# Moving the weight sums of the CZ and GC pair products from a VectorE add to accumulating DMAs on the GpSimd queue

A Trainium2 kernel in raw Bass, reviewed for correctness before it was run.

## The reference

~~~python
import jax, jax.numpy as jnp
from jax import lax
import numpy as np
D_MODEL = 1024
BATCH = 1
SEQ = 512
DEPTH = 1
DEC_BATCH = 8
DEC_SEQ = 1
PAST_LEN = 4096
PAGE_SIZE = 128
CHUNK_A = 128
A_WIDTH = D_MODEL
A_HEADS = 8
A_HEAD_DIM = A_WIDTH // A_HEADS
B_HEADS = 4
B_KEY_DIM = D_MODEL // 2
B_VAL_DIM = D_MODEL
B_HK = B_KEY_DIM // B_HEADS
B_HV = B_VAL_DIM // B_HEADS
GATE_RANK = 16
GATE_NORMALIZER = 16.0
CHUNK_B = 64
N_MEM = 256
C_HEADS = 4
C_WIDTH = D_MODEL
C_HD = C_WIDTH // C_HEADS
N_BRANCH = 3
EPS = 1e-6
IN_SIZES = (A_WIDTH, A_WIDTH, A_WIDTH, B_KEY_DIM, B_KEY_DIM, B_VAL_DIM, GATE_RANK,
            B_VAL_DIM, C_WIDTH, C_WIDTH, N_BRANCH * D_MODEL)
IN_COLS = sum(IN_SIZES)
kernel_name = "gated_parallel_gmlp_gla_memxattn_step"
def rmsnorm(x, g):
    xf = x.astype(jnp.float32)
    y = xf * lax.rsqrt(jnp.mean(xf * xf, axis=-1, keepdims=True) + EPS)
    return (y * g.astype(jnp.float32)).astype(x.dtype)
def layernorm(x, g, b):
    xf = x.astype(jnp.float32)
    mu = jnp.mean(xf, axis=-1, keepdims=True)
    var = jnp.mean(jnp.square(xf - mu), axis=-1, keepdims=True)
    y = (xf - mu) * lax.rsqrt(var + EPS)
    return (y * g.astype(jnp.float32) + b.astype(jnp.float32)).astype(x.dtype)
def split_proj(h, w_in):
    offs = np.cumsum(IN_SIZES)[:-1].tolist()
    return jnp.split(h @ w_in, offs, axis=-1)
def spatial_mix(vn, w_s, b_s, n_pos):
    wm = jnp.tril(w_s[:, :n_pos, :n_pos])
    s = jnp.einsum('hts,bnshc->bnthc', wm, vn)
    return s + b_s[:, :n_pos].T[:, :, None].astype(s.dtype)
def gla_prep(b_q, b_k, b_v, b_gd, w_g_up, b_g):
    lead = b_q.shape[:-1]
    f32 = jnp.float32
    q = b_q.astype(f32).reshape(*lead, B_HEADS, B_HK) * (B_HK ** -0.5)
    k = b_k.astype(f32).reshape(*lead, B_HEADS, B_HK)
    v = b_v.astype(f32).reshape(*lead, B_HEADS, B_HV)
    glog = jax.nn.log_sigmoid((b_gd @ w_g_up + b_g).astype(f32)) / GATE_NORMALIZER
    return q, k, v, glog.reshape(*lead, B_HEADS, B_HK)
def gla_chunked(q, k, v, g):
    Bn, T, H, K = q.shape
    V = v.shape[-1]
    n = T // CHUNK_B
    rs = lambda a: a.reshape(Bn, n, CHUNK_B, H, a.shape[-1])
    q, k, v, g = rs(q), rs(k), rs(v), rs(g)
    bcum = jnp.cumsum(g, axis=2)
    q_dec = q * jnp.exp(bcum)
    k_dec = k * jnp.exp(-bcum)
    mask = jnp.tril(jnp.ones((CHUNK_B, CHUNK_B), dtype=bool))
    scores = jnp.where(mask, jnp.einsum('bnchk,bnjhk->bnhcj', q_dec, k_dec), 0.0)
    o_intra = jnp.einsum('bnhcj,bnjhv->bnchv', scores, v)
    b_last = bcum[:, :, -1]
    chunk_kv = jnp.einsum('bnchk,bnchv->bnhkv', k * jnp.exp(b_last[:, :, None] - bcum), v)
    def step(S, xs):
        qd, bl, kv = xs
        o_inter = jnp.einsum('bchk,bhkv->bchv', qd, S)
        return jnp.exp(bl)[..., None] * S + kv, o_inter
    S0 = jnp.zeros((Bn, H, K, V), jnp.float32)
    S_fin, o_inter = lax.scan(step, S0, (jnp.moveaxis(q_dec, 1, 0), jnp.moveaxis(b_last, 1, 0),
                                         jnp.moveaxis(chunk_kv, 1, 0)))
    o = o_intra + jnp.moveaxis(o_inter, 0, 1)
    return o.reshape(Bn, T, H, V), S_fin
def gla_recurrent(q, k, v, g, S0):
    def step(S, xs):
        qt, kt, vt, gt = xs
        S = jnp.exp(gt)[..., None] * S + kt[..., None] * vt[..., None, :]
        return S, jnp.einsum('bhk,bhkv->bhv', qt, S)
    S, o = lax.scan(step, S0.astype(jnp.float32),
                    (jnp.moveaxis(q, 1, 0), jnp.moveaxis(k, 1, 0), jnp.moveaxis(v, 1, 0), jnp.moveaxis(g, 1, 0)))
    return jnp.moveaxis(o, 0, 1), S
def gla_out(o, gn_g, b_z, dtype):
    lead = o.shape[:-2]
    on = rmsnorm(o, gn_g).reshape(*lead, B_VAL_DIM).astype(dtype)
    return on * jax.nn.silu(b_z)
def mem_kv(mem, g_mem, w_mem_kv):
    kv = rmsnorm(mem, g_mem) @ w_mem_kv
    mk, mv = jnp.split(kv, 2, axis=-1)
    Bn = mem.shape[0]
    return mk.reshape(Bn, N_MEM, C_HEADS, C_HD), mv.reshape(Bn, N_MEM, C_HEADS, C_HD)
def cross_attn(c_q, mk, mv):
    lead = c_q.shape[:-1]
    q = c_q.reshape(*lead, C_HEADS, C_HD)
    s = jnp.einsum('bthd,bmhd->bhtm', q, mk).astype(jnp.float32) * (C_HD ** -0.5)
    p = jax.nn.softmax(s, axis=-1).astype(mv.dtype)
    return jnp.einsum('bhtm,bmhd->bthd', p, mv).reshape(*lead, C_WIDTH)
def merge(gate_logits, b_gate, outs, w_branch, w_out):
    lead = gate_logits.shape[:-1]
    gates = jax.nn.sigmoid(gate_logits + b_gate).reshape(*lead, N_BRANCH, D_MODEL)
    br = jnp.stack(outs, axis=-2)
    proj = jnp.einsum('btic,icd->btid', br, w_branch)
    return jnp.sum(gates * proj, axis=-2) @ w_out
def layer_prompt(x, mem, l, p):
    (g_norm, w_in, b_gate, w_s, b_s, ln_v_g, ln_v_b, w_g_up, b_g, gn_g,
     g_mem, w_mem_kv, w_branch, w_out) = p
    Bn, T, _ = x.shape
    h = rmsnorm(x, g_norm[l])
    a_u, a_v, a_z, b_q, b_k, b_v, b_gd, b_z, c_q, c_z, gl = split_proj(h, w_in[l])
    a_u, a_v = jax.nn.gelu(a_u), jax.nn.gelu(a_v)
    vn = layernorm(a_v, ln_v_g[l], ln_v_b[l]).reshape(Bn, T // CHUNK_A, CHUNK_A, A_HEADS, A_HEAD_DIM)
    s = spatial_mix(vn, w_s[l], b_s[l], CHUNK_A).reshape(Bn, T, A_WIDTH)
    out_a = a_u * s * jax.nn.silu(a_z)
    q, k, v, g = gla_prep(b_q, b_k, b_v, b_gd, w_g_up[l], b_g[l])
    o, S = gla_chunked(q, k, v, g)
    out_b = gla_out(o, gn_g[l], b_z, x.dtype)
    mk, mv = mem_kv(mem, g_mem[l], w_mem_kv[l])
    out_c = cross_attn(c_q, mk, mv) * jax.nn.silu(c_z)
    x = x + merge(gl, b_gate[l], (out_a, out_b, out_c), w_branch[l], w_out[l])
    return x, S, mk, mv
def layer_sample(x, S0, mk, mv, l, p):
    (g_norm, w_in, b_gate, w_s, b_s, ln_v_g, ln_v_b, w_g_up, b_g, gn_g,
     g_mem, w_mem_kv, w_branch, w_out) = p
    Bn, T, _ = x.shape
    h = rmsnorm(x, g_norm[l])
    a_u, a_v, a_z, b_q, b_k, b_v, b_gd, b_z, c_q, c_z, gl = split_proj(h, w_in[l])
    a_u, a_v = jax.nn.gelu(a_u), jax.nn.gelu(a_v)
    vn = layernorm(a_v, ln_v_g[l], ln_v_b[l]).reshape(Bn, T, A_HEADS, A_HEAD_DIM)
    s = spatial_mix(vn[:, None], w_s[l], b_s[l], T)[:, 0].reshape(Bn, T, A_WIDTH)
    out_a = a_u * s * jax.nn.silu(a_z)
    q, k, v, g = gla_prep(b_q, b_k, b_v, b_gd, w_g_up[l], b_g[l])
    o, S = gla_recurrent(q, k, v, g, S0)
    out_b = gla_out(o, gn_g[l], b_z, x.dtype)
    out_c = cross_attn(c_q, mk, mv) * jax.nn.silu(c_z)
    x = x + merge(gl, b_gate[l], (out_a, out_b, out_c), w_branch[l], w_out[l])
    return x, S, vn
def setup_inputs(seed: int = 0) -> dict:
    key = jax.random.key(seed)
    ks = jax.random.split(key, 24)
    f32 = jnp.float32
    nrm = lambda k, shape, sc: jax.random.normal(k, shape, f32) * sc
    return {
        "x_prompt": nrm(ks[0], (BATCH, SEQ, D_MODEL), 1.0),
        "x_sample": nrm(ks[1], (DEC_BATCH, DEC_SEQ, D_MODEL), 1.0),
        "state_gla": nrm(ks[2], (DEPTH, DEC_BATCH, B_HEADS, B_HK, B_HV), 0.5),
        "cache_mem_k": nrm(ks[3], (DEPTH, DEC_BATCH, N_MEM, C_HEADS, C_HD), 1.0),
        "cache_mem_v": nrm(ks[4], (DEPTH, DEC_BATCH, N_MEM, C_HEADS, C_HD), 1.0),
        "mem_prompt": nrm(ks[5], (BATCH, N_MEM, D_MODEL), 1.0),
        "g_norm": 1.0 + nrm(ks[6], (DEPTH, D_MODEL), 0.05),
        "w_in": nrm(ks[7], (DEPTH, D_MODEL, IN_COLS), D_MODEL ** -0.5),
        "b_gate": nrm(ks[8], (DEPTH, N_BRANCH * D_MODEL), 0.1),
        "w_s": nrm(ks[9], (DEPTH, A_HEADS, CHUNK_A, CHUNK_A), CHUNK_A ** -0.5),
        "b_s": 1.0 + nrm(ks[10], (DEPTH, A_HEADS, CHUNK_A), 0.1),
        "ln_v_g": 1.0 + nrm(ks[11], (DEPTH, A_WIDTH), 0.05),
        "ln_v_b": nrm(ks[12], (DEPTH, A_WIDTH), 0.05),
        "w_g_up": nrm(ks[13], (DEPTH, GATE_RANK, B_KEY_DIM), GATE_RANK ** -0.5),
        "b_g": nrm(ks[14], (DEPTH, B_KEY_DIM), 0.1),
        "gn_g": 1.0 + nrm(ks[15], (DEPTH, B_HV), 0.05),
        "g_mem": 1.0 + nrm(ks[16], (DEPTH, D_MODEL), 0.05),
        "w_mem_kv": nrm(ks[17], (DEPTH, D_MODEL, 2 * C_WIDTH), D_MODEL ** -0.5),
        "w_branch": nrm(ks[18], (DEPTH, N_BRANCH, A_WIDTH, D_MODEL), A_WIDTH ** -0.5),
        "w_out": nrm(ks[19], (DEPTH, D_MODEL, D_MODEL), D_MODEL ** -0.5),
        "g_final": 1.0 + nrm(ks[20], (D_MODEL,), 0.05),
    }
def reference(x_prompt, x_sample, state_gla, cache_mem_k, cache_mem_v, mem_prompt,
              g_norm, w_in, b_gate, w_s, b_s, ln_v_g, ln_v_b, w_g_up, b_g, gn_g,
              g_mem, w_mem_kv, w_branch, w_out, g_final):
    p = (g_norm, w_in, b_gate, w_s, b_s, ln_v_g, ln_v_b, w_g_up, b_g, gn_g,
         g_mem, w_mem_kv, w_branch, w_out)
    xp, xs = x_prompt, x_sample
    gla_p, mk_p, mv_p, gla_s, v_s = [], [], [], [], []
    for l in range(DEPTH):
        xp, S_p, mk, mv = layer_prompt(xp, mem_prompt, l, p)
        gla_p.append(S_p)
        mk_p.append(mk)
        mv_p.append(mv)
        xs, S_s, vn = layer_sample(xs, state_gla[l], cache_mem_k[l], cache_mem_v[l], l, p)
        gla_s.append(S_s)
        v_s.append(vn)
    y_prompt = rmsnorm(xp, g_final)
    y_sample = rmsnorm(xs, g_final)
    state_gla_prompt = jnp.stack(gla_p).astype(x_prompt.dtype)
    cache_mem_k_prompt = jnp.stack(mk_p)
    cache_mem_v_prompt = jnp.stack(mv_p)
    state_gla_sample = jnp.stack(gla_s).astype(x_sample.dtype)
    state_gmlp_v_sample = jnp.stack(v_s)
    return (y_prompt, y_sample, state_gla_prompt, cache_mem_k_prompt, cache_mem_v_prompt,
            state_gla_sample, state_gmlp_v_sample)
_drawn_inputs = setup_inputs
def setup_inputs(seed=0):
    import zlib
    import numpy as np
    out = dict(_drawn_inputs(seed))
    spreads = {}
    factors = {'b_gate': 3.911, 'b_s': 2.957, 'gn_g': 4.042, 'cache_mem_k': 3.839, 'cache_mem_v': 3.033}
    for name, (base, spread) in spreads.items():
        noise = np.random.default_rng([zlib.crc32(name.encode()), seed]).standard_normal(out[name].shape)
        drawn = base * np.exp(spread * noise) if base else spread * noise
        out[name] = __import__('jax').numpy.asarray(drawn.astype(out[name].dtype))
    for name, factor in factors.items():
        out[name] = (out[name] * factor).astype(out[name].dtype)
    return out
~~~

## The kernel before

This version passed the check below.

Parts that the change does not touch are left out, as marked.

~~~python
from contextlib import ExitStack
import concourse.bass as bass
from concourse import mybir
ALU = mybir.AluOpType
ACT = mybir.ActivationFunctionType
F32 = mybir.dt.float32
F32R = mybir.dt.float32r
AX_X = mybir.AxisListType.X
P = 128
D = 1024
KT = D // P
T = 512
NT = T // P
B = 8
TT = T + B
HALF = TT // 2
MEM = 256
MT = MEM // P
BH, BK, BV = 4, 128, 256
CH = 4
CD = 256
AH = 8
RANK = 16
SUB = 64
EPS = 1e-6
Q_SCALE = BK ** -0.5
C_SCALE = CD ** -0.5
TRI = 1.0 / 16.0
O_AU, O_AV, O_AZ = 0, D, 2 * D
O_QK = 3 * D
O_BV = O_QK + D
O_GD = O_BV + D
O_BZ = O_GD + RANK
O_CQ = O_BZ + D
O_CZ = O_CQ + D
O_GA = O_CZ + D
O_GB = O_GA + D
O_GC = O_GB + D
NAMES = ["QK", "K", "V", "BV", "BZ", "CQ", "GB", "AZ", "PB", "AV", "AU", "GA", "PA", "CZ", "GC", "PC", "OUT"]
BLK = {n: i for i, n in enumerate(NAMES)}
NTILES = KT * len(NAMES)
HX = 2 * P
X_A, X_S, X_B, X_M = 0, KT, 1 + KT, 1 + 2 * KT
X_T = 4
TR = {n: KT * i for i, n in enumerate(["K", "BV", "AV"])}
ST = {n: KT * i for i, n in enumerate(["PB", "AU", "PA", "PC"])}
HALVED = ("BV", "AV")
BEHIND = [NAMES[BLK[n] + 1] for n in HALVED]
FAST = ("CZ", "GC")
BEFORE = NAMES[BLK[FAST[0]] - 1]
PAIRS = 4 * len(FAST)
FIRST_TILE = KT * BLK[FAST[0]]
UNIT = {"A11": 0, "S2": 1, "S3": 2, "S1": 3, "A12": 4, "S4": 5, "A22": 6}
ORDER = [("P1", 0), ("P5", 0), ("P2", 0), ("P6", 0), ("P1", 1), ("P7", 0), ("P4", 0), ("P6", 1), ("P5", 1), ("P7", 1), ("P2", 1)]
# ... lines 55 to 57 left out
IRREGULAR = {"QK", "K", "V", "BV", "BZ", "CQ", "GB", "AZ", "PB", "AV", "AU", "GA", "PA", "CZ", "GC"}
# ... lines 59 to 71 left out
def bass_gated_parallel_step(nc, x_prompt, x_sample, state_gla, cache_mem_k, cache_mem_v,
# ... lines 73 to 76 left out
    scr_kT = nc.dram_tensor("scr_kT", [P, KT, MEM], F32, kind="Internal").ap()
    scr_qT = nc.dram_tensor("scr_qT", [P, KT, T], F32, kind="Internal").ap()
    scr_v = nc.dram_tensor("scr_v", [B, D], F32, kind="Internal").ap()
    scr_q = nc.dram_tensor("scr_q", [B, D], F32, kind="Internal").ap()
    scr_a = nc.dram_tensor("scr_a", [B, D], F32, kind="Internal").ap()
# ... lines 82 to 92 left out
    with ExitStack() as ctx:
        def sb(name, shape, dt=F32):
            return ctx.enter_context(nc.sbuf_tensor(name, shape, dt))
        def overlay(*layouts):
            out = []
            for n, layout in enumerate(layouts):
                own = ExitStack()
                out.append([own.enter_context(nc.sbuf_tensor(*t)) for t in layout])
# ... lines 101 to 106 left out
        def sem(name):
            if name not in sems:
                sems[name] = ctx.enter_context(nc.semaphore(name))
# ... lines 110 to 114 left out
        KH = KT // 2
# ... lines 116 to 225 left out
        mm = ctx.enter_context(nc.psum_tensor("mm", [P, 2, 2, 512], F32))
        p45 = ctx.enter_context(nc.psum_tensor("p45", [P, 2, 512], F32))
        p67 = ctx.enter_context(nc.psum_tensor("p67", [P, 2, 512], F32))
# ... lines 229 to 246 left out
        T_ORDER = ("T2", "T4", "T1", "T3")
# ... lines 248 to 255 left out
        def unit_of(buf, unit, q):
            s = slot(unit, q)
            return buf[:, KH * s:KH * s + KH, :]
        def raw_part(q, unit):
            r = raw[:, q % 2]
            k0, c0 = {"A11": (0, 0), "S3": (0, 0), "A21": (0, 1), "S1": (0, 1), "A12": (1, 0), "S4": (1, 0), "A22": (1, 1)}[unit]
            return r[:, KH * k0:KH * k0 + KH, c0 * P:(c0 + 1) * P]
        def both(buf, one, q):
            s = slot(one, q)
            return buf[:, KH * s:KH * s + 2 * KH, :].rearrange("p (a k) c -> p a k c", a=2)
        def raw_both(q, row):
            return raw[:, q % 2, KH * row:KH * row + KH, :].rearrange("p k (a c) -> p a k c", a=2)
        def bank(i):
# ... lines 269 to 300 left out
        def _(sp):
            for n in range(2):
                sp.dma_start(x0_in[:, n, :], x_prompt[0, n * P:(n + 1) * P, :]).then_inc(sem(f"x_loaded{n}"), 16)
            w_src = source["QK"].rearrange("(k p) c -> p k c", p=P)
            sp.dma_start(raw[:, 0, :, 0:P], w_src[:, :, 0:P]).then_inc(sem("w_first"), 16)
            sp.dma_start(raw[:, 0, :, P:2 * P], w_src[:, :, P:2 * P]).then_inc(w_loaded[0], 16)
            sp.dma_start(raw[:, 1], w_src[:, :, 2 * P:4 * P]).then_inc(w_loaded[1], 16)
            x_src = x_prompt[0, HX:T, :].rearrange("(n p) d -> p n d", p=P)
            sp.dma_start(x0_in[:, 2:4, :], x_src).then_inc(sem("x_loaded2"), 16)
            sp.dma_start(mem_in, mem_prompt[0].rearrange("(n p) d -> p n d", p=P)).then_inc(sem("mem_loaded"), 16)
            for name in NAMES:
                def body(it, g):
                    for s in range(2):
                        wait(sp, split_done, g + 2 * s - 2)
                        src = source[name][:, bass.ds(it * 512 + 256 * s, 256)]
                        sp.dma_start(raw[:, s], src.rearrange("(k p) c -> p k c", p=P)).then_inc(w_loaded[s], 16)
                if name == "QK":
                    body(1, 4)
# ... lines 319 to 339 left out
        def _(pool):
# ... lines 341 to 403 left out
                load_q(b)
            pool.wait_ge(stage_used, ST["PB"] + KT)
            for i in range(B * MT):
                b = (i + 1) // 2
                if i >= 4:
                    pool.wait_ge(sem("dsc_done"), CH * (i - 3))
                if i % 2 == 1 and 3 <= b < B:
                    load_q(b)
                src = cache_mem_k[0, i // 2].rearrange("(n p) h d -> p n (h d)", p=P)[:, i % 2, :]
                pool.dma_start(kc[:, i % 4], src).then_inc(sem(f"ring_loaded{i % 4}"), 16)
            pool.wait_ge(sem("rows_up"), 3)
            pool.dma_start(in_pieces(scr_a), rows8).then_inc(sem("rows_stored"), 16)
            pool.wait_ge(sem("rows_stored"), 48)
            pool.dma_start(stok[:, :], scr_a).then_inc(sem("as_loaded"), 16)
            pool.wait_ge(sem("dsc_done"), CH * B * MT)
            pool.dma_start(lng, ln_v_g[0:1, :].broadcast_to([P, D])).then_inc(sem("a_loaded"), 16)
            pool.dma_start(lnb, ln_v_b[0:1, :].broadcast_to([P, D])).then_inc(sem("a_loaded"), 16)
            pool.dma_start(bs_bc.rearrange("p h t -> p (h t)"), b_s.rearrange("l h t -> l (h t)").broadcast_to([P, D])).then_inc(sem("a_loaded"), 16)
            pool.dma_start(ws_raw, w_s[0].rearrange("h t s -> t h s")).then_inc(sem("ws_loaded"), 16)
            pool.wait_ge(sem("vns_ready"), 1)
            pool.dma_start(vn_sample.rearrange("l b t h c -> (l b t) (h c)"), stok[:, :]).then_inc(sem("vns_stored"), 16)
            pool.wait_ge(sem("vns_stored"), 16)
            pool.dma_start(v_rows, vn_sample.rearrange("l b t h c -> (l b t h) c")).then_inc(sem("as_loaded"), 16)
            def load_v(i):
                g, m, j = i // 8, i // 4 % 2, i % 4
                src = cache_mem_v[0, 4 * g + j].rearrange("(n p) h d -> p n (h d)", p=P)[:, m, :]
                loaded = sem("vc_first_loaded") if i < 2 else sem(f"ring_loaded{(i - 2) % 4}")
                pool.dma_start(v_slots[i], src).then_inc(loaded, 16)
            pool.wait_ge(sem("vn_ready"), NT)
            pool.wait_ge(sem("vns_ready"), 1)
            load_v(0)
            load_v(1)
            pool.wait_ge(sem("mix_done"), AH)
            for i in range(2, B * MT):
                if i >= 6:
                    pool.wait_ge(sem("dpv_done"), i - 3)
                load_v(i)
            pool.wait_ge(sem("mix_lo"), AH)
            for n in range(2):
                pool.wait_ge(spilled["K"][n], 16 * KT // 2)
                pool.wait_ge(spilled["CQ"][n], 16 * KT // 2)
            pool.wait_ge(sem("kv_stored"), 32)
            for h in range(CH):
                if h >= 1:
                    pool.wait_ge(sem("ap_lo"), 3 * h)
                pool.dma_start(q_raw, scr_qT[:, 2 * h:2 * h + 2, :]).then_inc(sem("att_loaded"), 16)
                pool.dma_start(k_raw, scr_kT[:, 2 * h:2 * h + 2, :]).then_inc(sem("att_loaded"), 16)
                pool.dma_start(v_raw, v_prompt[0, 0].rearrange("(n p) h d -> p n h d", p=P)[:, :, h, :]).then_inc(sem("att_loaded"), 16)
            pool.wait_ge(sem("oc_lo"), CH + 1)
            pool.wait_ge(prod_done, first("GC") + KT)
            pool.dma_start(x_in, x_prompt[0].rearrange("(n p) d -> p n d", p=P)).then_inc(sem("end_loaded"), 16)
            pool.dma_start(gf_bc, g_final.rearrange("(a d) -> a d", a=1).broadcast_to([P, D])).then_inc(sem("end_loaded"), 16)
            pool.wait_ge(sem("merged"), 2 * KT)
            pool.wait_ge(sem("m_hi"), KT)
            pool.wait_ge(sem("m_lo"), KT)
            pool.dma_start(xs_in, x_sample.rearrange("b t d -> (b t) d")).then_inc(sem("end_loaded"), 16)
        @block.scalar
        def _(act):
            A = nc.scalar.activation
            steps = [0]
            def link(*instructions):
                for ins in instructions:
                    ins.then_inc(sem("act_link"), 1)
                steps[0] += len(instructions)
                act.wait_ge(sem("act_link"), steps[0])
            def hi(t, j, pair_loads, paired=False):
                if isinstance(t, int) and t >= NTILES:
                    return
                act.wait_ge(sem("w_first") if isinstance(t, int) and t == 0 else w_loaded[j // 2], pair_loads)
                wait(act, prod_done, t - 2 if paired else t - 3)
                A(w_hi[:, j], raw[:, j // 2, :, (j % 2) * P:(j % 2 + 1) * P], ACT.Copy).then_inc(hi_ready, 1)
            def square(rows, out, col):
                n = rows.shape[0]
                return A(out, rows, ACT.Square, accum_out=ssq[0:n, col:col + 1])
            def mem_squares():
                act.wait_ge(sem("mem_loaded"), 16)
                link(square(mem_in[:, 0, :], junk, 5))
                act.wait_ge(sem("x_sq"), 3)
                A(rstd[:, 5:5 + MT], ssq[:, 5:5 + MT], ACT.Sqrt, scale=1.0 / D, bias=eps_col[:, :]).then_inc(sem("rt_x"), 1)
            def mem_hi_part(k):
                act.wait_ge(sem("xT_done"), X_M + k + 1)
                A(x_hi[:, k, 0:MEM], x_bank(X_M + k), ACT.Copy, scale=gm1[:, k:k + 1]).then_inc(sem("xT_hi"), 1)
            def x_hi_part(u):
                k, c0 = (u - X_A, 0) if u < X_S else (u - X_B, HX)
                act.wait_ge(sem("xT_done"), u + 1)
                A(h_hi[:, k, c0:c0 + HX], x_bank(u), ACT.Copy, scale=gn1[:, k:k + 1]).then_inc(sem("xT_hi"), 1)
            def evac_first(j):
                act.wait_ge(sem("first_done"), j + 1)
                A(t1[:, j, 0:HX], mm[:, j % 2, j // 2, 0:HX], ACT.Copy).then_inc(sem("first_evac"), 1)
            for at, src in ((0, g_norm), (KT, g_mem), (2 * KT, b_gate), (5 * KT, gn_g), (42, b_g)):
                rows = src[0].rearrange("(k p) -> k p", p=P)
# ... lines 495 to 532 left out
            def evac_values(it, j, g):
                if j % 2 == 0:
                    return
                act.wait_ge(prod_done, g + j + 1)
                cs = slice((4 * it + j - 1) * P, (4 * it + j + 1) * P)
                for n in range(MT):
                    A(tok[:, 2 + n, cs], mm[:, j // 2, n, 0:2 * P], ACT.Copy).then_inc(evac_done, 1)
# ... lines 540 to 568 left out
            def evac(name, it, j, g):
# ... lines 570 to 598 left out
                if name == "K":
                    ins = A(stage[:, j % 2, 0:MEM], mm[:, j % 2, 0, 0:MEM], ACT.Copy)
                elif name in ("PB", "PA", "PC", "OUT"):
                    ins = A(st, src, ACT.Copy)
                elif name == "CQ":
                    A(qsT[:, :, c], mm[:, j % 2, 1, HALF - B:HALF], ACT.Copy).then_inc(sem("qs_ready"), 1)
                    ins = A(st, src, ACT.Copy)
                elif name == "QK":
                    if c >= X_T:
                        A(t1[:, c, 0:HX], mm[:, j % 2, 0, 0:HX], ACT.Copy)
                    ins = A(t1[:, c, HX:TT], mm[:, j % 2, c // 2 if c < X_T else 1, 0:TT - HX], ACT.Copy)
                elif name == "BZ":
                    ins = A(out3(mz), src, ACT.Silu)
                elif name == "AZ":
                    ins = A(out3(t1), src, ACT.Silu)
                elif name == "AU":
                    ins = A(st, src, ACT.Gelu_apprx_tanh)
                else:
# ... lines 617 to 737 left out
            def decode_exp():
                act.wait_ge(sem("dmx"), 1)
                A(p32, p67[0:B * CH, 0, 0:MEM], ACT.Exp, scale=C_SCALE, bias=dstat[0:B * CH, 1:2],
                  accum_out=dstat[0:B * CH, 2:3]).then_inc(sem("dexp"), 1)
            def t_hi(n):
                name = T_ORDER[n]
                act.wait_ge(sem("sums"), 4)
                if name == "T1":
                    act.wait_ge(sem("merged"), KH)
                if name == "T3":
                    act.wait_ge(sem("merged"), KT)
                A(t_home[name][0], t_sum[name], ACT.Copy).then_inc(sem("t_hi"), 1)
            def unit_hi(unit, q):
                if unit in ("A11", "A12"):
                    act.wait_ge(w_loaded[q % 2], 16 * (2 * BLK[FAST[0]] + q // 2 + 1))
                else:
                    act.wait_ge(sem("sums"), 4 + 2 * q + 1)
# ... lines 755 to 757 left out
            def sums_hi(q):
                act.wait_ge(sem("sums"), 4 + 2 * q + 1)
                wait_slot(act, "S3", q)
                wait_slot(act, "S1", q)
                if slot("S3", q) < 7:
                    ins = A(both(w_hi_units, "S3", q), raw_both(q, 0), ACT.Copy)
# ... lines 764 to 777 left out
            def next_hi(j):
                t = FIRST_TILE + 2 * PAIRS + j
                if j == 1:
                    wait_product(act, "P6", PAIRS - 1)
                    wait_product(act, "P7", PAIRS - 1)
                hi(t, j, 16 * (2 * t // KT + 1))
            def pair_copy(q):
# ... lines 785 to 797 left out
            def pair_five(q):
                wait_product(act, "P5", q)
                A(p5_copy, banks(q)[2], ACT.Copy).then_inc(sem("pair_copied"), 1)
            def leave(q, half, cols, src, sign):
                c = 2 * (q % 4) + half
                if FAST[q // 4] == "CZ":
                    return A(t1[:, c, cols], src, ACT.Silu, scale=sign)
                return A(t1[:, c, cols], src, ACT.Sigmoid, scale=sign, bias=bg1[:, 2 * KT + c:2 * KT + c + 1])
            def pair_leave_first(q):
# ... lines 807 to 809 left out
                if q >= 4:
                    act.wait_ge(sem("oc_lo"), (1, 2, 4, 5)[q - 4])
                leave(q, 0, slice(0, HALF), banks(q)[0], 1.0).then_inc(evac_done, 1)
            def pair_leave_low(q):
                wait_product(act, "P4", q)
                leave(q, 1, slice(0, HALF), banks(q)[1], -1.0).then_inc(sem("low_left"), 1)
                if q == 4:
                    act.wait_ge(sem("oc_lo"), 3)
                act.wait_ge(sem("pair_added"), 2 * q + 1)
                leave(q, 1, slice(HALF, TT), c22, -1.0)
            def pair_leave_last(q):
                act.wait_ge(sem("pair_added"), 2 * q + 2)
                leave(q, 0, slice(HALF, TT), c12, 1.0).then_inc(evac_done, 1)
            def pair_ahead(q, part):
                if q == PAIRS:
                    if part == 0:
# ... lines 826 to 889 left out
            def out_hi(j):
                t = first("OUT") + j
                act.wait_ge(w_loaded[j % 4 // 2], 16 * (2 * BLK["OUT"] + j // 4 + 1))
                src = raw[:, j % 4 // 2, :, (j % 2) * P:(j % 2 + 1) * P]
                if j < 4:
# ... lines 895 to 899 left out
            def out_evac(j):
# ... lines 901 to 903 left out
                A(stage[:, j % 2, 0:TT - 256], o_bank[j % 4][:, 0:TT - 256], ACT.Copy).then_inc(evac_done, 1)
            def out_square(rows, col, part, squared):
                r, w = rows.shape[0], rows.shape[1]
                wait(act, sem("o_sq"), squared)
                A(o_junk[0:r, 0:w], rows, ACT.Square, accum_out=osq[0:r, col, part:part + 1]).then_inc(sem("o_sq"), 1)
            def out_full(rows, col):
                r = rows.shape[0]
# ... lines 911 to 995 left out
        def _(pe):
            MM, TRP = nc.tensor.matmul, nc.tensor.transpose
# ... lines 998 to 1064 left out
            def product(name, q):
# ... lines 1066 to 1070 left out
                else:
                    pe.wait_ge(sem("unit_lo"), 4 * q + {"A11": 1, "S2": 2, "S3": 3, "S1": 3, "A12": 4}[unit])
                if q == 0 and name in ("P4", "P5", "P6", "P7"):
                    pe.wait_ge(sem("t_lo"), T_ORDER.index({"P4": "T4", "P5": "T1", "P6": "T2", "P7": "T3"}[name]) + 1)
# ... lines 1075 to 1263 left out
            def decode(name, c):
                if name == "AU" and c == 2:
                    pe.wait_ge(sem("dsc_done"), B * MT * CH)
                    pe.wait_ge(tr_used, TR["AV"] + KT)
                    pe.wait_ge(sem("rows_up"), 3)
# ... lines 1269 to 1454 left out
            for name in NAMES[:-1]:
# ... lines 1456 to 1468 left out
                if name == "PC":
                    pe.wait_ge(sem("oc_lo"), CH + 1)
                if name in FAST:
                    for p in range(4):
                        pairs(4 * FAST.index(name) + p)
                    continue
                def body(it, g):
                    for j in range(4):
                        if name == "V":
                            project_values(it, j, g)
                        elif name in HALVED:
                            project_halves(name, it, j, g)
                        elif name != "QK" or g + j >= X_T:
                            project(name, j, g + j)
                        if name in TR and name not in HALVED and j >= 1:
# ... lines 1484 to 1491 left out
        def _(dve):
            V = nc.vector
# ... lines 1494 to 1500 left out
            def lo(t, j):
                if isinstance(t, int) and t >= NTILES:
                    return
                dve.wait_ge(hi_ready, t + 1)
                V.tensor_tensor(w_lo[:, j], raw[:, j // 2, :, (j % 2) * P:(j % 2 + 1) * P], f32(w_hi[:, j]),
                                ALU.subtract).then_inc(split_done, 1)
            def t_lo(n):
                name = T_ORDER[n]
                dve.wait_ge(sem("t_hi"), n + 1)
                V.tensor_tensor(t_home[name][1], t_sum[name], f32(t_home[name][0]), ALU.subtract).then_inc(sem("t_lo"), 1)
            def t_parts(c):
                if c == 0:
                    V.tensor_tensor(quarter(t1, 0, 0), f32(quarter(h_hi, 0, 0)), f32(quarter(h_lo, 0, 0)), ALU.add)
                    link(V.tensor_tensor(quarter(t1, 0, 1), f32(quarter(h_hi, 0, 1)), f32(quarter(h_lo, 0, 1)), ALU.add))
                if c == 1:
                    V.tensor_tensor(quarter(t1, 1, 0), f32(quarter(h_hi, 1, 0)), f32(quarter(h_lo, 1, 0)), ALU.add)
                    link(V.tensor_tensor(quarter(t1, 1, 1), f32(quarter(h_hi, 1, 1)), f32(quarter(h_lo, 1, 1)), ALU.add))
                if c == 2:
                    V.tensor_tensor(t_sum["T1"], quarter(t1, 0, 0), quarter(t1, 0, 1), ALU.subtract).then_inc(sem("sums"), 1)
                    V.tensor_tensor(t_sum["T3"], quarter(t1, 1, 1), quarter(t1, 0, 1), ALU.subtract).then_inc(sem("sums"), 1)
                if c == 3:
                    dve.wait_ge(sem("sums"), 1)
                    V.scalar_tensor_tensor(out=t_sum["T2"], in0=t_sum["T1"], scalar=-1.0, in1=quarter(t1, 1, 1),
                                           op0=ALU.mult, op1=ALU.subtract).then_inc(sem("sums"), 1)
                    dve.wait_ge(sem("sums"), 3)
                    V.scalar_tensor_tensor(out=t_sum["T4"], in0=t_sum["T2"], scalar=-1.0, in1=quarter(t1, 1, 0),
                                           op0=ALU.mult, op1=ALU.subtract).then_inc(sem("sums"), 1)
                if 4 <= c <= 6:
                    t_lo(c - 4)
            def unit_lo(unit, q):
                dve.wait_ge(sem("unit_hi"), 4 * q + {"A11": 1, "S2": 2, "A12": 4}[unit])
                src = s2_sum if unit == "S2" else raw_part(q, unit)
                V.tensor_tensor(unit_of(w_lo_units, unit, q), src, f32(unit_of(w_hi_units, unit, q)),
                                ALU.subtract).then_inc(sem("unit_lo"), 1)
            def sums_lo(q):
                dve.wait_ge(sem("unit_hi"), 4 * q + 3)
                if slot("S3", q) < 7:
                    ins = V.tensor_tensor(both(w_lo_units, "S3", q), raw_both(q, 0), f32(both(w_hi_units, "S3", q)), ALU.subtract)
                else:
                    V.tensor_tensor(unit_of(w_lo_units, "S3", q), raw_part(q, "S3"), f32(unit_of(w_hi_units, "S3", q)), ALU.subtract)
                    ins = V.tensor_tensor(unit_of(w_lo_units, "S1", q), raw_part(q, "S1"), f32(unit_of(w_hi_units, "S1", q)), ALU.subtract)
                ins.then_inc(sem("unit_lo"), 1)
            def last_lo(q):
                dve.wait_ge(hi_ready, FIRST_TILE + 2 * q + 2)
                if slot("S4", q) < 7:
                    ins = V.tensor_tensor(both(w_lo_units, "S4", q), raw_both(q, 1), f32(both(w_hi_units, "S4", q)), ALU.subtract)
                else:
                    V.tensor_tensor(unit_of(w_lo_units, "S4", q), raw_part(q, "S4"), f32(unit_of(w_hi_units, "S4", q)), ALU.subtract)
                    ins = V.tensor_tensor(unit_of(w_lo_units, "A22", q), raw_part(q, "A22"), f32(unit_of(w_hi_units, "A22", q)), ALU.subtract)
                ins.then_inc(split_done, 2)
            def pair_sums(q):
                dve.wait_ge(sem("unit_lo"), 4 * q + 1)
                odd_tile = raw[:, q % 2, :, P:2 * P].rearrange("p (a k) c -> p a k c", a=2)
                link(V.tensor_tensor(raw_both(q, 0), raw_both(q, 0), odd_tile, ALU.add))
                V.tensor_tensor(s2_sum, raw_part(q, "S3"), raw_part(q, "A22"), ALU.add).then_inc(sem("sums"), 1)
            def last_sum(q):
                dve.wait_ge(sem("unit_lo"), 4 * q + 4)
                V.tensor_tensor(raw_part(q, "S4"), s2_sum, raw_part(q, "A12"), ALU.add).then_inc(sem("sums"), 1)
            def add_low(q):
                wait_product(dve, "P7", q)
                dve.wait_ge(sem("pair_copied"), copied("P5", q))
                if q >= 1:
                    dve.wait_ge(evac_done, FIRST_TILE + 2 * q)
                V.tensor_tensor(c22, banks(q)[1], p5_copy, ALU.add).then_inc(sem("pair_added"), 1)
            def add_high(q):
                wait_product(dve, "P3", q)
                dve.wait_ge(sem("pair_copied"), copied("P6", q))
                V.tensor_tensor(c12, banks(q)[2], u2_copy, ALU.add).then_inc(sem("pair_added"), 1)
            def pair_ahead(q, part):
                if q == PAIRS:
                    if part == 0:
                        lo(FIRST_TILE + 2 * PAIRS, 0)
                    elif part == 2:
                        lo(FIRST_TILE + 2 * PAIRS + 1, 1)
                elif part == 0:
                    unit_lo("A11", q)
                    pair_sums(q)
                elif part == 1:
                    unit_lo("S2", q)
                else:
                    sums_lo(q)
                    unit_lo("A12", q)
                    last_sum(q)
            def pairs(q):
                name, p = FAST[q // 4], q % 4
                if q == 0:
                    att_lo(0)
                    t_lo(3)
                    unit_lo("A11", 1)
                    att_max(0)
                    last_lo(0)
                    pair_sums(1)
                else:
                    add_high(q - 1)
                    last_lo(q)
                    if q % 2 == 0:
                        att_max(q // 2)
                    pair_ahead(q + 1, 0)
                hooks(name, 2 * p)
                add_low(q)
                if q % 2 == 1:
                    att_out_lo(q // 2)
                pair_ahead(q + 1, 1)
                pair_ahead(q + 1, 2)
                hooks(name, 2 * p + 1)
                if q == PAIRS - 1:
                    add_high(q)
            def values_lo(c, n, out, count):
                dve.wait_ge(out, count)
                rows = (slice(None), slice(c - 1, c + 1), slice(n * P, (n + 1) * P))
                V.tensor_tensor(x_lo[rows], mm[:, n, 1, 0:2 * P].rearrange("p (a b) -> p a b", b=P), f32(x_hi[rows]),
                                ALU.subtract).then_inc(sem("v_rows_lo"), 1)
            def post(name, it, j, g):
                c = it * 4 + j
                cs = bass.ds(c * P, P)
                if name in TR:
                    dve.wait_ge(tr_done, c + (TR[name] + 1))
                    src = p45[:, j % 2, :].rearrange("p (n c) -> p n c", c=P)
                    if name == "K":
                        V.tensor_copy(tok[:, 0:2, cs], src[:, 0:MT, :]).then_inc(tr_used, 1)
                    else:
                        if name == "BV":
                            dve.wait_ge(sem("v_hi"), c + 1)
                            V.tensor_tensor(x_lo[:, c, 256:T], p45[:, j % 2, 0:256], f32(x_hi[:, c, 256:T]), ALU.subtract).then_inc(tr_used, 1)
                            if j % 2 == 1:
                                values_lo(c, 0, sem("rows0_out"), c // 2 + 1)
                        else:
                            V.tensor_copy(tok[:, 2:4, cs], src[:, 0:2, :]).then_inc(tr_used, 1)
                if name in ST:
                    dve.wait_ge(evac_done, g + j + 1)
                    s = stage[:, j % 2, :]
                    row = bass.ds(c, 1)
                    if name == "AU":
                        V.tensor_tensor(t1[:, c, :], t1[:, c, :], s, ALU.mult).then_inc(stage_used, 1)
                    if name == "PB":
                        V.tensor_tensor(mz[:, c, :], gate[:, c, :], s, ALU.mult).then_inc(stage_used, 1)
                    if name in ("PA", "PC"):
# ... lines 1638 to 1640 left out
                        dve.wait_ge(stage_used, c + (ST[name] + 1))
                        V.tensor_tensor(m2, m2, g2, ALU.add).then_inc(sem("merged"), 1)
                    if name == "PC":
                        dve.wait_ge(sem("m_hi"), c + 1)
                        V.tensor_tensor(h_lo[:, row, :], mz[:, row, :], f32(h_hi[:, row, :]), ALU.subtract).then_inc(sem("m_lo"), 1)
            def hooks(name, c):
                if name == "QK" and c == 1:
                    dve.wait_ge(sem("mem_loaded"), 16)
                    V.tensor_tensor_reduce(junk_v, mem_in[:, 1, :], mem_in[:, 1, :], 1.0, 0.0, ALU.mult, ALU.add,
                                           ssq[:, 6:7]).then_inc(sem("x_sq"), 1)
                    dve.wait_ge(sem("rt_x"), 5)
# ... lines 1652 to 1660 left out
                if name == "K" and 1 <= c <= 4:
                    if c == 1:
                        dve.wait_ge(sem("xT_done"), X_M + KT)
                    for k in (2 * c - 2, 2 * c - 1):
                        V.tensor_tensor(h_sum[:, k, :], f32(h_hi[:, k, :]), f32(h_lo[:, k, :]), ALU.add).then_inc(sem("h_sum"), 1)
                q = KT * (BLK[name] - BLK["BZ"]) + c
                if name == "V" and c == 1:
                    dve.wait_ge(sem("gdT_ready"), 1)
# ... lines 1669 to 1682 left out
                if 4 <= q <= 16:
                    n, step = divmod(q - 4, 3)
                    if step == 0:
# ... lines 1686 to 1691 left out
                        if n < NT:
                            gla_carried(n)
                    elif step == 1:
                        gla_masks(n)
                        if n < NT - 1:
# ... lines 1697 to 1731 left out
                if name == "AU":
# ... lines 1733 to 1748 left out
                    if c == 3:
                        dve.wait_ge(sem("dpT_done"), 1)
                        dve.wait_ge(sem("sel_ready"), 1)
                        pT = p67[:, 1, 0:MT * B * CH].rearrange("p (m b h) -> p m b h", b=B, h=CH)
                        for g in range(2):
                            V.tensor_copy(pz[:, :, 4 * g:4 * g + 4, 4 * g:4 * g + 4], pT[:, :, 4 * g:4 * g + 4, :]).then_inc(sem("pm_ready"), 1)
# ... lines 1755 to 1797 left out
            def gla_min(a):
# ... lines 1799 to 1803 left out
                for h in range(BH):
                    dve.wait_ge(sem("z_abs"), BH * a + h + 1)
                    V.tensor_scalar(decay[:, h, 2 * Q4 * a:2 * Q4 * (a + 1)], z_bank[h], bgc[:, h:h + 1], 0.0,
                                    ALU.add, ALU.min).then_inc(sem("z_used"), 1)
            def gla_sums(h):
                dve.wait_ge(sem("zln"), 2)
                dve.wait_ge(sem("z_used"), 2 * BH)
                link(V.tensor_tensor(decay[:, h, :], decay[:, h, :], zabs[:, h, :], ALU.subtract))
                V.tensor_tensor_scan(out=decay[:, h, :], data0=block_mask, data1=decay[:, h, :], initial=0.0,
                                     op0=ALU.mult, op1=ALU.add).then_inc(sem("summed"), 1)
            def gla_args(n):
                t0 = n * P
# ... lines 1816 to 1825 left out
            def gla_carried(n):
                t0 = n * P
                first_sum, high = decay[:, :, t0 + SUB - 1:t0 + SUB], decay[:, :, t0 + SUB:t0 + P]
                if n >= 1:
                    dve.wait_ge(sem("kv_done"), n)
                V.tensor_tensor(eB[:, :, SUB:P], high, first_sum.broadcast_to([P, BH, SUB]), ALU.add).then_inc(sem("args"), 1)
                dve.wait_ge(sem("exps"), 5 * n + 5)
                V.scalar_tensor_tensor(out=eB, in0=t1[:, 0:BH, n * P:(n + 1) * P], scalar=Q_SCALE, in1=eB, op0=ALU.mult,
# ... lines 1834 to 1886 left out
            def sample_state(b):
# ... lines 1888 to 1897 left out
                for h in range(BH):
                    dve.wait_ge(sem("tmp_kv"), BH * b + h + 1)
                    V.scalar_tensor_tensor(out=s_in[:, s, h, :], in0=s_in[:, s, h, :], scalar=egs[:, h, b:b + 1],
                                           in1=tmp_kv[:, h, :], op0=ALU.mult, op1=ALU.add).then_inc(sem("ss_ready"), 1)
            def ln_stats(i, rows, out):
                r = rows.shape[0]
# ... lines 1904 to 1911 left out
            def ln_affine(rows, mean, inv, ready):
                r = rows.shape[0]
                dve.wait_ge(sem("a_loaded"), 48)
                link(V.scalar_tensor_tensor(out=rows, in0=rows, scalar=mean, in1=lng[0:r, :], op0=ALU.subtract, op1=ALU.mult))
                V.scalar_tensor_tensor(out=rows, in0=rows, scalar=inv, in1=lnb[0:r, :], op0=ALU.mult, op1=ALU.add).then_inc(ready, 1)
            def ln_tile(n):
                ln_affine(tok[:, n, :], ln_mean[:, n, 0:1], ln_inv[:, n:n + 1], sem("vn_ready"))
# ... lines 1919 to 1933 left out
            def decode_scores(tiles):
                for i in tiles:
# ... lines 1936 to 1939 left out
                    for h in range(CH):
                        k = kc[:, i % 4, h * CD:(h + 1) * CD]
                        V.tensor_tensor_reduce(k, k, q_bc[:, b % 3, h * CD:(h + 1) * CD], 1.0, 0.0, ALU.mult, ALU.add,
                                               sc[:, m, b * CH + h:b * CH + h + 1]).then_inc(sem("dsc_done"), 1)
            def decode_softmax():
                n = B * CH
# ... lines 1946 to 1975 left out
            def out_place(j):
                dve.wait_ge(tr_done, KT * len(TR) + j + 1)
                cs = slice(j * P, (j + 1) * P)
                V.tensor_tensor(tok[:, 2:4, cs], p45[:, j % 2, 0:256].rearrange("p (n c) -> p n c", c=P), x_in[:, 2:4, cs],
                                ALU.add).then_inc(tr_used, 1)
                V.tensor_tensor(stok[:, cs], p67[0:B, j % 2, 0:P], xs_in[:, cs], ALU.add).then_inc(tr_used, 1)
            def out_add(n, half):
                g, cs = 2 * n + half, slice(512 * half, 512 * half + 512)
                dve.wait_ge(prod_done, first("OUT") + KT + g + 1)
                V.tensor_tensor(tok[:, n, cs], o_bank[g], x_in[:, n, cs], ALU.add).then_inc(sem("o_added"), 1)
            def out_scale(n, squared):
                dve.wait_ge(sem("o_sq"), squared)
                V.tensor_scalar(obias[:, n, :], osq[:, n, 0:1], 1.0 / D, EPS, ALU.mult, ALU.add).then_inc(sem("o_scaled"), 1)
                V.tensor_tensor(tok[:, n, 0:512], tok[:, n, 0:512], gf_bc[:, 0:512], ALU.mult).then_inc(sem("o_scaled"), 1)
            def out_root(rows, col, scaled):
# ... lines 1991 to 2021 left out
            def x_square(n):
                V.tensor_tensor_reduce(junk_v, x0_in[:, n, :], x0_in[:, n, :], 1.0, 0.0, ALU.mult, ALU.add,
                                       ssq[:, n:n + 1]).then_inc(sem("x_sq"), 1)
            def x_root(rows, cols, roots):
                dve.wait_ge(sem("rt_x"), roots)
                V.reciprocal(rstd[0:rows, cols], rstd[0:rows, cols]).then_inc(sem("x_rs"), 1)
            def x_scale(n, c0, c1):
                V.tensor_scalar(x0_in[:, n, c0:c1], x0_in[:, n, c0:c1], rstd[:, n:n + 1], None, ALU.mult).then_inc(sem("x_n"), 1)
# ... lines 2030 to 2100 left out
_INS = ['x_prompt', 'x_sample', 'state_gla', 'cache_mem_k', 'cache_mem_v', 'mem_prompt', 'g_norm', 'w_in',
        'b_gate', 'w_s', 'b_s', 'ln_v_g', 'ln_v_b', 'w_g_up', 'b_g', 'gn_g', 'g_mem', 'w_mem_kv', 'w_branch',
        'w_out', 'g_final']
_OUTS = [((1, 512, 1024), 'float32'), ((8, 1, 1024), 'float32'), ((1, 1, 4, 128, 256), 'float32'),
         ((1, 1, 256, 4, 256), 'float32'), ((1, 1, 256, 4, 256), 'float32'), ((1, 8, 4, 128, 256), 'float32'),
         ((1, 8, 1, 8, 128), 'float32')]
def kernel(**inputs):
# ... lines 2108 to 2113 left out
    for name in _INS:
        a = _np.ascontiguousarray(inputs[name])
        arrays[f"in_{name}_dram"] = a
        args.append(nc.dram_tensor(f"in_{name}_dram", a.shape, _mybir.dt.from_np(a.dtype), kind="ExternalInput").ap())
    for i, (shape, dtype) in enumerate(_OUTS):
        dt = _mybir.dt.from_np(_np.dtype(dtype))
        args.append(nc.dram_tensor(f"out_{i}_dram", shape, dt, kind="ExternalOutput").ap())
# ... lines 2121 to 2124 left out
~~~

## The change

The seven-product scheme for CZ and GC needs S3 = A11 + A21 and S1 = A21 + A22 in `raw` before the hi/lo split. VectorE formed both with one wide `tensor_tensor` add per pair. The new version lets GpSimd form them with two accumulating DMAs that read the odd weight tile again from DRAM, and interleaves these with the attention head loads. VectorE then only waits on `sums_loaded` and forms `s2_sum`, which takes a large add and a `link` off its critical path.

~~~diff
--- before.py
+++ after.py
@@ -442,14 +442,27 @@
             for n in range(2):
                 pool.wait_ge(spilled["K"][n], 16 * KT // 2)
                 pool.wait_ge(spilled["CQ"][n], 16 * KT // 2)
             pool.wait_ge(sem("kv_stored"), 32)
-            for h in range(CH):
+            def odd_tile(q, r):
+                cols = slice((q % 4) * 2 * P + P, (q % 4) * 2 * P + 2 * P)
+                return source[FAST[q // 4]][r * KH * P:(r + 1) * KH * P, cols].rearrange("(k p) c -> p k c", p=P)
+            def pair_sums(q):
+                pool.wait_ge(w_loaded[q % 2], 16 * (2 * BLK[FAST[0]] + q // 2 + 1))
+                pool.dma_start(raw_part(q, "S1"), odd_tile(q, 1), accum_op=ALU.add).then_inc(sem("sums_loaded"), 16)
+                pool.wait_ge(sem("unit_lo"), 4 * q + 1)
+                pool.dma_start(raw_part(q, "S3"), odd_tile(q, 0), accum_op=ALU.add).then_inc(sem("sums_loaded"), 16)
+            def load_head(h):
                 if h >= 1:
                     pool.wait_ge(sem("ap_lo"), 3 * h)
                 pool.dma_start(q_raw, scr_qT[:, 2 * h:2 * h + 2, :]).then_inc(sem("att_loaded"), 16)
                 pool.dma_start(k_raw, scr_kT[:, 2 * h:2 * h + 2, :]).then_inc(sem("att_loaded"), 16)
                 pool.dma_start(v_raw, v_prompt[0, 0].rearrange("(n p) h d -> p n h d", p=P)[:, :, h, :]).then_inc(sem("att_loaded"), 16)
+            load_head(0)
+            for q in range(PAIRS):
+                pair_sums(q)
+                if q % 2 == 0 and q // 2 + 1 < CH:
+                    load_head(q // 2 + 1)
             pool.wait_ge(sem("oc_lo"), CH + 1)
             pool.wait_ge(prod_done, first("GC") + KT)
             pool.dma_start(x_in, x_prompt[0].rearrange("(n p) d -> p n d", p=P)).then_inc(sem("end_loaded"), 16)
             pool.dma_start(gf_bc, g_final.rearrange("(a d) -> a d", a=1).broadcast_to([P, D])).then_inc(sem("end_loaded"), 16)
@@ -1548,11 +1561,9 @@
                     V.tensor_tensor(unit_of(w_lo_units, "S4", q), raw_part(q, "S4"), f32(unit_of(w_hi_units, "S4", q)), ALU.subtract)
                     ins = V.tensor_tensor(unit_of(w_lo_units, "A22", q), raw_part(q, "A22"), f32(unit_of(w_hi_units, "A22", q)), ALU.subtract)
                 ins.then_inc(split_done, 2)
             def pair_sums(q):
-                dve.wait_ge(sem("unit_lo"), 4 * q + 1)
-                odd_tile = raw[:, q % 2, :, P:2 * P].rearrange("p (a k) c -> p a k c", a=2)
-                link(V.tensor_tensor(raw_both(q, 0), raw_both(q, 0), odd_tile, ALU.add))
+                dve.wait_ge(sem("sums_loaded"), 32 * (q + 1))
                 V.tensor_tensor(s2_sum, raw_part(q, "S3"), raw_part(q, "A22"), ALU.add).then_inc(sem("sums"), 1)
             def last_sum(q):
                 dve.wait_ge(sem("unit_lo"), 4 * q + 4)
                 V.tensor_tensor(raw_part(q, "S4"), s2_sum, raw_part(q, "A12"), ALU.add).then_inc(sem("sums"), 1)
@@ -1573,10 +1584,10 @@
                     elif part == 2:
                         lo(FIRST_TILE + 2 * PAIRS + 1, 1)
                 elif part == 0:
                     unit_lo("A11", q)
+                elif part == 1:
                     pair_sums(q)
-                elif part == 1:
                     unit_lo("S2", q)
                 else:
                     sums_lo(q)
                     unit_lo("A12", q)
@@ -1588,9 +1599,8 @@
                     t_lo(3)
                     unit_lo("A11", 1)
                     att_max(0)
                     last_lo(0)
-                    pair_sums(1)
                 else:
                     add_high(q - 1)
                     last_lo(q)
                     if q % 2 == 0:
~~~

## The check

The check is the build for the chip, then a run in the instruction-level simulator with its race detector on. The run must end, and the outputs must be finite and agree with the reference within bounds. The ways it can end:

A. it passes
B. a data race: two accesses to the same memory (SBUF, PSUM or DRAM) that nothing orders, a PSUM bank conflict among them
C. a semaphore race: a wait that different increments can meet, or an increment or clear that is not ordered with a wait and can change what the wait sees
D. deadlock or hang: instructions wait on each other for ever, whether the build finds the cycle, the simulator stops, or the run times out
E. NaN or inf turns up in an output or on the way
F. wrong values: finite, but they differ from the reference by more than the check allows
G. a read of memory that was never written or still holds another tile's data, or an access out of bounds
H. the build refuses the kernel: no space, an operand or instruction that the hardware rules do not allow, or a check of the builder such as low-precision accumulation
I. the chip stops the program with an error

## The review, before the run

**Values and layout.** `odd_tile(q, 1)` is the lower K half of columns 128..255 of the pair, which is A22. It is added onto `raw_part(q, "S1")`, which holds A21. `odd_tile(q, 0)` is A21 from DRAM, added onto `raw_part(q, "S3")`, which holds A11. These are the two sums of the old add. Reading A21 from DRAM means S3 does not depend on whether S1 has already overwritten A21. Both sides are [128, 4, 128], and both appear to be fp32 (the declaration of `raw` is not shown). Safe.

**Legality.** The accumulate is issued from GpSimd, the engine that the Trainium skill's page "DMA: Bandwidth & Descriptors" requires for it. Destination elements are named once.

**`raw` against its writers and readers.** S1 waits for `w_loaded[q % 2]` at `16 * (2 * BLK[FAST[0]] + q // 2 + 1)`, the same count as `unit_hi`. No product reads A21 raw. S3 waits for `unit_lo` at `4 * q + 1`, so both the hi copy and the lo subtraction of A11 are finished. `unit_lo` gets four increments per pair (A11, S2, sums, A12), so the count is right. The next load into the same half waits for `split_done` from `last_lo`. Safe, provided the wait on `sums_loaded` really covers both DMAs.

**Deadlock.** `load_head(1)` sits before `pair_sums(1)` and waits for `ap_lo >= 3`. Three per head fits the q, k and v splits of `att_lo(0)`, which opens `pairs(0)`. VectorE's `pair_sums(1)` comes later, in `pair_ahead(1, 1)`. Heads 2 and 3 follow the same pattern before `att_max`. Pair 0 needs GpSimd past `dpv_done` and `mix_lo`. The code for those is not shown, but `att_lo(0)` already depended on them. Probably no cycle.

**`sums_loaded`: least trust.** Every pair puts two increments of 16 on this one semaphore, and VectorE waits for `32 * (q + 1)`. The total is correct: 8 pairs give 256. The question is whether only the DMAs of pairs 0..q can supply that value.

Take q = 1, where VectorE waits for 64:
- S1(0) and S3(0) give 32, and S1(1) gives 48.
- GpSimd issues S3(1) and does not wait for it. As q is odd, no `load_head` comes next.
- GpSimd goes straight to `pair_sums(2)`. It waits only for `w_loaded[0]` and then issues S1(2), which also adds 16.

The load behind that `w_loaded[0]` is released by `split_done` from `last_lo(0)`. In `pairs(0)`, `last_lo(0)` runs before `add_low(0)` and `pair_ahead(1, 1)`, where VectorE waits for 64. So S1(2) is ordered neither after that wait nor after the completion of S3(1).

The value 64 can be reached as 48 + 16 from S1(2) while S3(1) is still in flight. Partial counts from the engines can mix in the same way. The same skill page says that DMAs on one queue do not complete in order and asks for one semaphore per in-flight slot.

The pattern, with no `load_head` in between, repeats at q = 3 to 4, 5 to 6 and 6 to 7, since the last has no head left to load. Pair 0 to 1 is protected, because `ap_lo >= 3` comes after VectorE's wait for pair 0.

If the early release happened, `s2_sum` and `sums_hi` would read S3 too soon. In simulated time S3(1) probably lands first, because S1(2) needs a fresh 1 MiB load. Wrong numbers are therefore less likely than an ordering report. The rest of the kernel splits such semaphores: `x_loaded0/1/2`, `w_first`, `ring_loaded{i % 4}`. Separate semaphores for S1 and S3, or by pair parity, would be a likely remedy here.

**Other reuse.** `s2_sum` is rewritten only after VectorE's wait on `sums_loaded`, whose S3 of pair q was issued after GpSimd's wait for `unit_lo` at `4 * q + 1`; VectorE issues that A11 subtraction after `last_sum(q - 1)`, so the wait covers the earlier read. `att_loaded` keeps its ordering through `ap_lo`. Numerics are one fp32 add, as before.

Chances: A 15%, B 10%, C 62%, D 7%, E 0.5%, F 2%, G 0.5%, H 2.5%, I 0.5%.

Forecast: C.

## The result

The version failed with a semaphore race.

~~~text
SemaphoreRace: Pool (I-715) increments semaphore 161:sums_loaded from 64 to 80 and is not ordered after DVE (I-10418)'s wait for it >= 64, which can be met by Pool (I-711) (incremented it to 48), Pool (I-713) (incremented it to 64) and also by Pool (I-713) (incremented it to 64) and this update: on hardware the wait may pass after either.
~~~

## The repair

A later version passed the same check. Against the failing version:

~~~diff
--- before.py
+++ after.py
@@ -441,18 +441,20 @@
             pool.wait_ge(sem("mix_lo"), AH)
             for n in range(2):
                 pool.wait_ge(spilled["K"][n], 16 * KT // 2)
                 pool.wait_ge(spilled["CQ"][n], 16 * KT // 2)
             pool.wait_ge(sem("kv_stored"), 32)
             def odd_tile(q, r):
                 cols = slice((q % 4) * 2 * P + P, (q % 4) * 2 * P + 2 * P)
                 return source[FAST[q // 4]][r * KH * P:(r + 1) * KH * P, cols].rearrange("(k p) c -> p k c", p=P)
             def pair_sums(q):
+                if q >= 1:
+                    pool.wait_ge(sem("sums_loaded"), 32 * q)
                 pool.wait_ge(w_loaded[q % 2], 16 * (2 * BLK[FAST[0]] + q // 2 + 1))
                 pool.dma_start(raw_part(q, "S1"), odd_tile(q, 1), accum_op=ALU.add).then_inc(sem("sums_loaded"), 16)
                 pool.wait_ge(sem("unit_lo"), 4 * q + 1)
                 pool.dma_start(raw_part(q, "S3"), odd_tile(q, 0), accum_op=ALU.add).then_inc(sem("sums_loaded"), 16)
             def load_head(h):
                 if h >= 1:
                     pool.wait_ge(sem("ap_lo"), 3 * h)
                 pool.dma_start(q_raw, scr_qT[:, 2 * h:2 * h + 2, :]).then_inc(sem("att_loaded"), 16)
                 pool.dma_start(k_raw, scr_kT[:, 2 * h:2 * h + 2, :]).then_inc(sem("att_loaded"), 16)
~~~

## Why

**The counts.** Each pair issues two accumulating DMAs, and both end in `.then_inc(sem("sums_loaded"), 16)`. Counted from zero, S1 and S3 of pair 0 bring the semaphore to 16 and 32. S1 and S3 of pair 1 bring it to 48 and 64, and S1 of pair 2 to 80.

The message gives the same values. I-711 ("incremented it to 48") is S1 of pair 1, I-713 (to 64) is S3 of pair 1, and I-715 (64 to 80) is S1 of pair 2. I-10418 is VectorE's `dve.wait_ge(sem("sums_loaded"), 32 * (q + 1))` at q = 1, which is 64.

**Why S1 of pair 2 can be early.** After issuing S3 of pair 1, GpSimd does not wait for it to land. For q = 1 the test `if q % 2 == 0 and q // 2 + 1 < CH` is false, so no `load_head` wait follows. `pair_sums(2)` waits only for `w_loaded[0]` and then issues S1.

The load behind that count waits for `split_done`, which `last_lo(0)` raises. In `pairs(0)` on VectorE, `last_lo(0)` stands before `pair_ahead(q + 1, 1)`, where the wait for 64 now sits. Nothing therefore places S1 of pair 2 after that wait, or after the landing of pair 1's two DMAs.

From 32, the wait needs 32 more. I-711 and I-713 supply them, but so do I-713 and I-715, with I-711 still in flight. That second set is the one the tool prints.

Only S1 of the next pair can step in. S3 of pair 2 waits for `unit_lo` at 9, and VectorE reaches that count only after its wait for 64.

**The repair.** It adds one guard in GpSimd's `pair_sums`: `if q >= 1:` with `pool.wait_ge(sem("sums_loaded"), 32 * q)`. No other line changes.

Before S1 of pair q is issued, the full 32·q must have arrived, and only the DMAs of earlier pairs can have supplied it. While VectorE's wait for 32·(q + 1) is unmet, only S1 and S3 of pair q can raise the count. VectorE waits for both together, so their order does not matter.

This is a cure and does not merely silence the check, because the wrong set of increments no longer exists. S1 of pair 2 may still run before VectorE reaches its wait, but by then the 64 is genuine. The guard adds no cycle, since it waits only for DMAs already issued. Its cost is that GpSimd holds back until the previous pair's sums have landed.

**What is not settled.** The message reports one boundary. By the same code, 3 to 4, 5 to 6 and 6 to 7 have no `load_head` between them either, but no run shows them separately. Whether the guard is needed at q = 1, or after the pairs followed by a `load_head`, depends on where `ap_lo` is raised, and those lines are left out above. Nor is it shown whether the failing version ever computed a wrong value.

## On a chip

Yes, harm is possible on a chip: the Trainium skill's page "DMA: Bandwidth & Descriptors" reports stale partitions measured on trn2 when two DMAs in flight share one semaphore, because early completions of the later one fill the count. Here VectorE could then read S3, or release ScalarE to split S1 and S3, before an accumulate had landed, giving finite wrong products. How often is not shown; S1 of pair 2 must first wait for a fresh weight load, which gives pair 1's DMAs time to land but does not guarantee that they have.

## The review in hindsight

The forecast was right. The deciding step was to follow GpSimd past S3 of pair 1 and see that "As q is odd, no `load_head` comes next". It then traced `w_loaded[0]` back to `last_lo(0)`, which precedes the wait for 64.

Two details need a note. The review built its main case on S3 of pair 1 missing ("48 + 16 from S1(2)"). By the code that case is open too, since nothing orders S1 of pair 2 after S3 of pair 1 has landed. The tool prints the other substitution: S3 of pair 1 and S1 of pair 2 count, while S1 of pair 1 is missing.

That difference matters for its proposed remedy, "Separate semaphores for S1 and S3, or by pair parity". Separate semaphores for S1 and S3 alone would leave S1 of pair 2 able to stand in for S1 of pair 1 on the S1 semaphore. Parity would close the case by the code, since S1 of pair 3 waits for a load released by `last_lo(1)`, after VectorE's wait for pair 1. Neither variant was run.

## What to carry to other kernels

When work moves from an engine to a stream of DMAs on one semaphore, a correct total is not enough. For each wait, ask whether the next DMA to raise that semaphore can be issued before the earlier ones have landed; if so, make the issuer wait for the full earlier count, or split the semaphore and check that the next trip to use each part is ordered after the wait on that part. Check every trip of an interleaved loop: a wait that happens to separate some trips, such as `load_head` here, may be absent from the others.
